# A change to a kernel

A Trainium2 kernel in Tile for eight cores. Each change is traced through the code before it is run; then its result is given, and at the end why.

## The inputs

From the reference program:

~~~python
D_MODEL = 1024
BATCH = 1
SEQ = 512
DEPTH = 1
CHUNK = 64
GMLP_BLOCK = 128
GMLP_GROUPS = 8
GMLP_WIDTH = D_MODEL
GMLP_GROUP_WIDTH = GMLP_WIDTH // GMLP_GROUPS
HEAD_DIM = 64
N_HEADS = D_MODEL // HEAD_DIM
N_KV_HEADS = 4
WINDOW = 128
WINDOW_CHUNKS = WINDOW // CHUNK
ATTN_WIDTH = N_HEADS * HEAD_DIM
KV_WIDTH = N_KV_HEADS * HEAD_DIM
IN_SPLITS = (GMLP_WIDTH, GMLP_WIDTH, ATTN_WIDTH, KV_WIDTH, KV_WIDTH, D_MODEL, D_MODEL)
IN_WIDTH = sum(IN_SPLITS)
N_GROUPS = 4
EXPERTS_PER_GROUP = 8
N_EXPERTS = N_GROUPS * EXPERTS_PER_GROUP
TOP_K = 2
D_EXPERT = D_MODEL // 2
EPS = 1e-6
NEG_INF = -1e30
kernel_name = "hybrid_gmlp_swa_hmoe_block"
_drawn_inputs = setup_float32
def setup_float32(seed: int = 0) -> dict:
    key = jax.random.key(0)
    ks = jax.random.split(key, 24)
    f32 = jnp.float32
    L = DEPTH
    def nrm(k, shape, scale):
        return jax.random.normal(k, shape, f32) * scale
    return {
        "x": nrm(ks[0], (BATCH, SEQ, D_MODEL), 1.0),
        "norm_mix_g": 1.0 + nrm(ks[1], (L, D_MODEL), 0.02),
        "w_in": nrm(ks[2], (L, D_MODEL, IN_WIDTH), D_MODEL ** -0.5),
        "gate_bias": nrm(ks[3], (L, 2 * D_MODEL), 0.1),
        "gmlp_ln_g": 1.0 + nrm(ks[4], (L, GMLP_WIDTH), 0.02),
        "gmlp_ln_b": nrm(ks[5], (L, GMLP_WIDTH), 0.02),
        "gmlp_w_s": nrm(ks[6], (L, GMLP_GROUPS, GMLP_BLOCK, GMLP_BLOCK), 0.5 * GMLP_BLOCK ** -0.5),
        "gmlp_b_s": 1.0 + nrm(ks[7], (L, GMLP_GROUPS, GMLP_BLOCK), 0.1),
        "attn_sinks": nrm(ks[8], (L, N_HEADS), 0.5),
        "w_branch_a": nrm(ks[9], (L, GMLP_WIDTH, D_MODEL), GMLP_WIDTH ** -0.5),
        "w_branch_b": nrm(ks[10], (L, ATTN_WIDTH, D_MODEL), ATTN_WIDTH ** -0.5),
        "w_out": nrm(ks[11], (L, D_MODEL, D_MODEL), D_MODEL ** -0.5),
        "norm_ffn_g": 1.0 + nrm(ks[12], (L, D_MODEL), 0.02),
        "w_router_group": nrm(ks[13], (L, D_MODEL, N_GROUPS), D_MODEL ** -0.5),
        "b_router_group": nrm(ks[14], (L, N_GROUPS), 0.01),
        "w_router_expert": nrm(ks[15], (L, D_MODEL, N_EXPERTS), D_MODEL ** -0.5),
        "b_router_expert": nrm(ks[16], (L, N_EXPERTS), 0.01),
        "w_gate": nrm(ks[17], (L, N_EXPERTS, D_MODEL, D_EXPERT), D_MODEL ** -0.5),
        "w_up": nrm(ks[18], (L, N_EXPERTS, D_MODEL, D_EXPERT), D_MODEL ** -0.5),
        "w_down": nrm(ks[19], (L, N_EXPERTS, D_EXPERT, D_MODEL), D_EXPERT ** -0.5),
        "norm_final_g": 1.0 + nrm(ks[20], (D_MODEL,), 0.02),
    }
def setup_float32(seed=0):
    import zlib
    import numpy as np
    out = dict(_drawn_inputs(seed))
    spreads = {}
    factors = {'gmlp_ln_g': 3.913,
     'gmlp_ln_b': 4.912,
     'attn_sinks': 3.509,
     'b_router_group': 4.166,
     'b_router_expert': 3.314,
     'norm_final_g': 2.95}
    for name, (base, spread) in spreads.items():
        noise = np.random.default_rng([zlib.crc32(name.encode()), seed]).standard_normal(out[name].shape)
        drawn = base * np.exp(spread * noise) if base else spread * noise
        out[name] = __import__('jax').numpy.asarray(drawn.astype(out[name].dtype))
    for name, factor in factors.items():
        out[name] = (out[name] * factor).astype(out[name].dtype)
    return out
def setup_inputs():
    return {k: jnp.asarray(v).astype(jnp.bfloat16) for k, v in setup_float32(0).items()}
~~~

## The kernel

This version passes the check below. Lines that stand in the diff are not repeated here, as marked.

~~~python
import numpy as np
import ml_dtypes
from concourse import mybir
import concourse.bass as bass
BF = mybir.dt.bfloat16
F32 = mybir.dt.float32
ACT = mybir.ActivationFunctionType
OP = mybir.AluOpType
AX = mybir.AxisListType
EPS = 1e-6
NEG = -1e30
CAP = 64
def input_shard_spec():
    E = ("core_a", "core_b", "hbm")
    C = ("core_a", "core_b")
    return {
        "gmlp_ln_g": (None, C),
        "gmlp_ln_b": (None, C),
        "gmlp_w_s": (None, C, None, None),
        "gmlp_b_s": (None, C, None),
        "attn_sinks": (None, C),
        "w_branch_a": (None, None, C),
        "w_branch_b": (None, None, C),
        "w_gate": (None, E, None, None),
        "w_up": (None, E, None, None),
        "w_down": (None, E, None, None),
    }
def _const_bf():
    p = np.arange(128)
    ident = np.eye(128)
    ltri = ((p[:, None] % 64) < (p[None, :] % 64)) * 1.0
    comb = ((p[:, None] % 64) == (p[None, :] % 64)) * 1.0
    ones = np.ones((128, 128))
    iota = np.broadcast_to(np.arange(1, CAP + 1), (128, CAP))
    return np.concatenate([ident, ltri, comb, ones, iota], 1).astype(ml_dtypes.bfloat16)
def _dist():
    i = np.arange(128)[:, None]
    j = np.arange(192)[None, :]
    dist = np.abs(i + 64 - j).astype(np.float32)
# ... lines 40 to 50 stand in the diff
    cbf_d = nc.inline_tensor(_const_bf(), name="const_bf")
    dist_d = nc.inline_tensor(_dist(), name="dist_tab")
    slope_d = nc.inline_tensor(_slopes(), name="slope_tab")
    V, S, P, T = nc.vector, nc.scalar, nc.gpsimd, nc.tensor
    dma = nc.sync.dma_start
    pid = nc.sync.partition_id()
    bit = nc.sync.snap(pid % 2)
# ... lines 58 to 63 stand in the diff
    with tc.sbuf_pool(name="sb", bufs=1) as sb, tc.psum_pool(name="ps", bufs=8) as psp:
        def tl(name, shape, dt=BF, tag=None, bufs=None):
            kw = {}
            if tag:
                kw["tag"] = tag
            if bufs:
                kw["bufs"] = bufs
            return sb.tile(shape, dt, name=name, **kw)
        def bank(name, shape=(128, 512), dt=F32):
            return psp.tile(list(shape), dt, name=name, tag="bank")
        st_all = tl("st_all", [128, 8, 12], F32)
        a_all = tl("a_all", [128, 8, 256])
        b_all = tl("b_all", [128, 8, 256])
        m_all = tl("m_all", [128, 8, 64])
        hn_all = tl("hn_all", [128, 8, 512])
        c_all = tl("c_all", [128, 8, 4], F32)
        y_all = [a_all, b_all]
        ho = hn_all[:].rearrange("p (j r) (u f) -> p j r u f", j=2, u=2)
        o_all = [ho[:, j].rearrange("p r u f -> p (r u) f") for j in range(2)]
        shared = dict(st=st_all, a=a_all, b=b_all, m=m_all, hn=hn_all, c=c_all,
                      y0=y_all[0], y1=y_all[1], o0=o_all[0], o1=o_all[1])
        bufs = [st_all, a_all, b_all, m_all, hn_all, c_all]
# ... lines 86 to 115 stand in the diff
        wqu = tl("wqu", [128, 2, 8, 256], tag="t8d")
        wq, wu = wqu[:, 0], wqu[:, 1]
# ... lines 118 to 137 stand in the diff
        wb = tl("wb", [128, 8, 256])
        dma(out=wa[:], in_=ins["w_branch_a"][0].rearrange("(k p) n -> p k n", p=128))
        dma(out=wb[:], in_=ins["w_branch_b"][0].rearrange("(k p) n -> p k n", p=128))
        xo = tl("xo", [128, 512])
        gf = tl("gf", [128, 512])
        gl = tl("gl", [128, 512])
        for hf in range(2):
            cs = slice(hf * 512, hf * 512 + 512)
            dma(out=xo[hf * 64:hf * 64 + 64, :], in_=xw.rearrange("(p r) d -> r p d", r=8)[bass.ds(pid, 1), :, cs].rearrange("o p d -> (o p) d"))
            dma(out=gf[hf * 64:hf * 64 + 64, :], in_=ins["norm_ffn_g"][0, cs].partition_broadcast(64))
            dma(out=gl[hf * 64:hf * 64 + 64, :], in_=ins["norm_final_g"][cs].partition_broadcast(64))
        wr = tl("wr", [128, 2, 4, 36])
        wrg = tl("wrg", [128, 2, 16])
        wre = tl("wre", [128, 2, 128])
        dma(out=wrg[:], in_=ins["w_router_group"][0].rearrange("(h p j) n -> p h (j n)", h=2, j=4))
        dma(out=wre[:], in_=ins["w_router_expert"][0].rearrange("(h p j) n -> p h (j n)", h=2, j=4))
        P.tensor_copy(wr[:, :, :, 0:4], wrg[:].rearrange("p h (j n) -> p h j n", j=4))
        P.tensor_copy(wr[:, :, :, 4:36], wre[:].rearrange("p h (j n) -> p h j n", j=4))
        br = tl("br", [128, 36])
        dma(out=br[:, 0:4], in_=ins["b_router_group"][0].partition_broadcast(128))
        last = dma(out=br[:, 4:36], in_=ins["b_router_expert"][0].partition_broadcast(128))
        wo = tl("wo", [128, 8, 1024], tag="t16")
        wor = ins["w_out"][0].rearrange("(k p) n -> p k n", p=128)
        pieces = [(wo[:, 2 * i:2 * i + 2, :], wor[:, 2 * i:2 * i + 2, :]) for i in range(4)]
        wge, wue = [], []
        for e in range(4):
            for nm, lst in (("w_gate", wge), ("w_up", wue)):
                t = tl(f"{nm}{e}", [128, 8, 512])
                src = ins[nm][0, e].rearrange("(k p) n -> p k n", p=128)
                pieces += [(t[:, 4 * i:4 * i + 4, :], src[:, 4 * i:4 * i + 4, :]) for i in range(2)]
                lst.append(t)
        state = {"next": 0, "last": last}
        def add_down():
            wd01 = tl("wd01", [128, 2, 4, 1024], tag="t16")
            wd2 = tl("wd2", [128, 4, 1024], tag="t8a")
            wd3 = tl("wd3", [128, 4, 1024], tag="t8e")
            wde = [wd01[:, 0], wd01[:, 1], wd2[:], wd3[:]]
            for e in (2, 3, 0, 1):
                src = ins["w_down"][0, e].rearrange("(k p) n -> p k n", p=128)
                for i in range(2):
                    pieces.append((wde[e][:, 2 * i:2 * i + 2, :], src[:, 2 * i:2 * i + 2, :]))
            return wde
        def release(point, after=None):
            n = dict(WINDOWS)[point]
            for i in range(n):
                if state["next"] >= len(pieces):
                    return
                dst, src = pieces[state["next"]]
                state["next"] += 1
                d = dma(out=dst, in_=src)
                tc.add_manual_dep(d.ins, state["last"].ins.name, ORD, reason="weights in order")
                if i == 0 and after is not None:
                    tc.add_manual_dep(d.ins, after.ins.name, DEP, reason="keep the queues free for an exchange")
                state["last"] = d
        release("start")
        nh = tl("nh", [128, 4], F32)
        P.memset(nh[:], -0.5)
        def rsqrt(out, in_, scale, n=1):
            t = tl(out.name + "_t", [128, n], F32)
            V.tensor_scalar(t[:], in_, scale, EPS, OP.mult, OP.add)
            P.tensor_tensor(out[:], t[:], nh[:, 0:n], OP.pow)
        with tc.collective(replica_groups=G, shared_outs=[t[:] for t in bufs], sems=len(shared)) as cc:
            sems = dict(zip(shared, cc.sems))
            def bcast(key, src, **kw):
                inc = cc.remote_dma_broadcast_einops(shared[key][:], src, remote_sem=sems[key], **kw)
                cc.wait_inc(sems[key], inc, acquire=[shared[key][:]])
# ... lines 204 to 232 stand in the diff
            for b in range(2):
# ... lines 234 to 242 stand in the diff
            uT = tl("uT", [128, 2, 256])
# ... lines 244 to 250 stand in the diff
                    for k in range(8):
# ... lines 252 to 292 stand in the diff
            wsT = tl("wsT", [128, 2, 128])
            V.tensor_copy(wsT[:], wsT_ps[:])
            V.memset(wsT[64:128, :, 0:64], 0.0)
            rs_ps = bank("rs_ps", [128, 2, 128])
# ... lines 297 to 303 stand in the diff
            for b in range(2):
                V.bn_aggr(mv[:, b, :], stx[:, :, b * 6:b * 6 + 6])
            rv = tl("rv", [128, 2], F32)
            rsqrt(rv, mv[:, :, 1], 1.0, 2)
            vn = tl("vn", [128, 2, 256])
            sv = bank("sv_ps", [128, 2, 2, 128])
            for b in range(2):
                V.tensor_scalar(vn[:, b, :], v_sb[:, b, :], mv[:, b, 0:1], rv[:, b:b + 1], OP.subtract, OP.mult)
# ... lines 312 to 351 stand in the diff
                t = tl(f"tg{i}", [128, 2, 256], F32)
                for c in range(2):
                    S.activation(t[:, c], gp[:, c], ACT.Tanh, bias=gbh[:, 2 * i + c:2 * i + c + 1], scale=0.5)
                tg.append(t)
            ya = bank("ya_ps", [128, 2, 256])
            yb = bank("yb_ps", [128, 2, 256])
            m1 = tl("m1", [128, 2, 256], F32, tag="t2", bufs=2)
            m2 = tl("m2", [128, 2, 256], F32, tag="t2", bufs=2)
            for yy, w, al, mm, t in ((ya, wa, a_all, m1, tg[0]), (yb, wb, b_all, m2, tg[1])):
                alv = al[:].rearrange("p (q s) (c t) -> p q c s t", s=2, c=2)
                for c in range(2):
                    for k in range(8):
                        T.matmul(yy[:, c, :], w[:, k, c * 128:(c + 1) * 128], alv[:, k // 2, k % 2], start=(k == 0), stop=(k == 7))
                mi = V.scalar_tensor_tensor(mm[:], t[:], 1.0, yy[:], OP.add, OP.mult)
            m_src = tl("m_src", [128, 8, 4, 16])
            V.tensor_tensor(m_src[:].rearrange("p s b i -> p b i s"), m1[:].rearrange("p c (b i s) -> p (c b) i s", b=2, s=8),
                            m2[:].rearrange("p c (b i s) -> p (c b) i s", b=2, s=8), OP.add)
            bcast("m", m_src[:].rearrange("p s b i -> p s (b i)"), **A2A)
            release("att_sent", after=mi)
            hp = bank("h_ps")
            mal = tl("mal", [128, 4, 4, 2, 16])
            mav = m_all[:].rearrange("p (c s) (b i) -> p c s b i", s=2, b=4)
            V.tensor_copy(mal[:, :, :, 0, :], mav[:, :, 0])
            S.copy(mal[:, :, :, 1, :], mav[:, :, 1])
            malf = mal[:].rearrange("p g (c b) s i -> p (g c) (b s i)", c=2)
            for k in range(8):
                for hf in range(2):
                    T.matmul(hp[hf * 64:hf * 64 + 64, :], malf[:, k, :], wo[:, k, hf * 512:hf * 512 + 512], start=(k == 0), stop=(k == 7))
            h = tl("h", [128, 512], F32)
            hi = V.scalar_tensor_tensor(h[:], hp[:], 0.5, xo[:], OP.mult, OP.add)
            release("m_sent", after=hi)
            def row_scale(src, name):
# ... lines 384 to 395 stand in the diff
            rh = row_scale(h[:], "nf")
            hg = tl("hg", [128, 512])
            V.tensor_tensor(hg[:], h[:], gf[:], OP.mult)
            hn = tl("hn", [128, 512])
            V.scalar_tensor_tensor(hn[:], h[:], rh[:], gf[:], OP.mult, OP.mult)
            bcast("hn", hn[:], **AG)
            hnT_ps = bank("hnT_ps", [128, 4, 128], BF)
            for j in range(4):
                T.transpose(hnT_ps[:, j, :], hg[:].rearrange("q (p j) -> q j p", j=4)[:, j, :], ident)
            hnT = tl("hnT", [128, 4, 128])
            V.tensor_copy(hnT[:], hnT_ps[:])
            lp = bank("l_ps", [128, 36])
            for d in range(2):
                for k in range(8):
                    hf, j = divmod(k, 4)
                    T.matmul(lp[d * 64:d * 64 + 64, :], hnT[:, j, hf * 64:hf * 64 + 64], wr[:, hf, j, :], start=(k == 0), stop=(k == 7))
            lg = tl("lg", [128, 36], F32)
            V.scalar_tensor_tensor(lg[:], lp[:], rh[:], br[:], OP.mult, OP.add)
            ngm = tl("ngm", [128, 1], F32)
            V.tensor_reduce(ngm[:], lg[:, 0:4], AX.X, OP.max, negate=True)
            ge = tl("ge", [128, 4], F32)
            gs = tl("gs", [128, 1], F32)
            S.activation(ge[:], lg[:, 0:4], ACT.Exp, bias=ngm[:], accum_out=gs[:])
            goff = tl("goff", [128, 4], F32)
            V.tensor_scalar(goff[:], lg[:, 0:4], ngm[:], 0.0, OP.add, OP.is_lt)
            el = tl("el", [128, 4, 8], F32)
            V.scalar_tensor_tensor(el[:], goff[:].unsqueeze(2).to_broadcast([128, 4, 8]), NEG,
                                   lg[:, 4:36].rearrange("p (g e) -> p g e", g=4), OP.mult, OP.add)
            elf = el[:].rearrange("p g e -> p (g e)")
            t8 = tl("t8", [128, 8], F32)
            V.max(t8[:], elf)
            nv1 = tl("nv1", [128, 1], F32)
            V.tensor_scalar(nv1[:], t8[:, 0:1], -1.0, None, OP.mult)
            ee = tl("ee", [128, 32], F32)
            S.activation(ee[:], elf, ACT.Exp, bias=nv1[:])
            se = tl("se", [128, 32], F32)
            ed = tl("ed", [128, 1], F32)
            V.scalar_tensor_tensor(se[:], elf, t8[:, 1:2], ee[:], OP.is_ge, OP.mult, accum_out=ed[:])
            V.tensor_tensor(ed[:], ed[:], gs[:], OP.mult)
            rd = tl("rd", [128, 1], F32)
            V.reciprocal(rd[:], ed[:])
            cw = tl("cw", [128, 32], F32)
            V.tensor_scalar(cw[:], se[:], rd[:], None, OP.mult)
            bcast("c", cw[:], rearrange="R p (S e) -> S p R e")
            cb = tl("cb", [128, 8, 4])
            ci = V.tensor_copy(cb[:], c_all[:])
            mk = tl("mk", [128, 8, 4])
            V.tensor_scalar(mk[:], c_all[:], 0.0, None, OP.is_gt)
            wde = add_down()
            release("c_sent", after=ci)
            pos = bank("pos_ps", [128, 8, 4])
# ... lines 447 to 469 stand in the diff
            for g in range(2):
                op_ = bank(f"ohT_ps{g}", [128, 8, 64], BF)
                for r in range(8):
                    T.transpose(op_[:, r, :], ohf[0:64, r, g * 128:(g + 1) * 128], ident[0:64, 0:64])
                V.tensor_copy(ohT[:, g], op_[:])
            sw_ps = bank("sw_ps", [128, 2, 4])
            for g in range(2):
                for r in range(8):
                    T.matmul(sw_ps[:, g, :], ohf[0:64, r, g * 128:(g + 1) * 128], cb[0:64, r, :], start=(r == 0), stop=(r == 7))
            sw = tl("sw", [128, 2], F32)
            for g in range(2):
                for q in range(2):
                    V.tensor_copy(sw[q * 64:q * 64 + 64, g:g + 1], sw_ps[q * 64:q * 64 + 64, g, 2 * g + q:2 * g + q + 1])
            hT = []
            for e in range(4):
                gu = bank(f"gu_ps{e}", [128, 2, 4, CAP])
                for i, w in enumerate((wge[e], wue[e])):
                    for n in range(4):
                        for k in range(8):
                            T.matmul(gu[:, i, n, :], w[:, k, n * 128:(n + 1) * 128], xe[:, k, e * CAP:(e + 1) * CAP], start=(k == 0), stop=(k == 7))
                sg = tl(f"sg{e}", [128, 4, CAP], F32, tag="sg", bufs=2)
                S.activation(sg[:], gu[:, 0], ACT.Silu)
                t = tl(f"hT{e}", [128, 4, CAP])
                V.tensor_tensor(t[:], sg[:], gu[:, 1], OP.mult)
                hT.append(t)
            ye = moe[:, 1].rearrange("p (j g f) -> p j g f", j=2, g=2)
            ysb = tl("ysb", [128, 2, 8, 256], tag="t8b")
            fp = bank("f_ps", [128, 2, 256])
            h2 = tl("h2", [128, 2, 256], F32, tag="t2", bufs=2)
            for j in range(2):
                for g in (1, 0):
                    yp = bank(f"ye_ps{j}{g}", [128, 2, 256])
                    for hf in range(2):
                        for n in range(4):
                            for q in range(2):
                                e = 2 * g + q
                                c0 = hf * 512 + j * 256
                                T.matmul(yp[q * 64:q * 64 + 64, hf, :], hT[e][:, n, :], wde[e][:, n, c0:c0 + 256], start=(n == 0), stop=(n == 3))
                    V.tensor_scalar(ye[:, j, g, :], yp[:].rearrange("p h f -> p (h f)"), sw[:, g:g + 1], None, OP.mult)
                for rp in range(4):
                    yp = bank(f"y_ps{j}{rp}", [128, 2, 256])
                    for ri in range(2):
                        for g in (1, 0):
                            for hf in range(2):
                                T.matmul(yp[hf * 64:hf * 64 + 64, ri, :], ohT[:, g, rp * 2 + ri, :], ye[:, j, g, hf * 256:hf * 256 + 256], start=(g == 1), stop=(g == 0))
                    if rp % 2:
                        S.copy(ysb[:, j, 2 * rp:2 * rp + 2, :], yp[:])
                    else:
                        V.tensor_copy(ysb[:, j, 2 * rp:2 * rp + 2, :], yp[:])
                bcast(f"y{j}", ysb[:, j], **A2A)
            hv = h[:].rearrange("p (j f) -> p j f", j=2)
            for j in range(2):
                for r in range(8):
                    T.matmul(fp[:, j, :], ident, y_all[j][:, r, :], start=(r == 0), stop=(r == 7))
                V.tensor_tensor(h2[:, j, :], fp[:, j, :], hv[:, j, :], OP.add)
            rl = row_scale(h2[:].rearrange("p j f -> p (j f)"), "nl")
            outv = outs[0][0].rearrange("(p r) f -> p r f", r=8)
            for j in range(2):
                on = tl(f"on{j}", [128, 256])
                V.scalar_tensor_tensor(on[:], h2[:, j, :], rl[:], gl[:, j * 256:(j + 1) * 256], OP.mult, OP.mult)
                bcast(f"o{j}", on[:], **AG)
                for hf in range(2):
                    c0 = hf * 512 + j * 256
                    dma(out=outv[:, :, c0:c0 + 256], in_=o_all[j][hf * 64:hf * 64 + 64])
~~~

## The check

Each version is built for the chip and then run in the instruction-level simulator with its race detector on. The run must end, and the outputs must be finite and agree with the reference within bounds. A version can fail by a data race, a semaphore race, a deadlock, NaN or inf, wrong values, a read of memory that it has not written, or a refusal by the build. The simulator fills memory that was never written with NaN and refuses most reads of bytes that still belong to an earlier tile. Tile gives a tile its slot at its first write; tiles of one tag take their slots in the order in which the code first writes them, while other ready work may be reordered; a deadlock over slots is found when the kernel is built.

## Change 1, to the kernel above

~~~diff
--- before.py
+++ after.py
@@ -40,11 +40,13 @@
     valid = np.where(i < 64, j < 128, j >= 64)
     d = np.where(valid, dist, 1e32)
     first = np.where(j < 64, 1e32, d)
-    t = np.stack([np.stack([first, d], 1), np.stack([d, d], 1)])
+    def pair(t):
+        return np.concatenate([t[:, 64:], t[:, :64], t[:, :64], t[:, 64:]], 1)
+    t = np.stack([np.stack([pair(first), pair(d)], 1), np.stack([pair(d), pair(d)], 1)])
     return t.astype(ml_dtypes.bfloat16)
 def _slopes():
     return -np.power(2.0, -8.0 * (np.arange(16) + 1) / 16).astype(np.float32).reshape(4, 4)
-WINDOWS = [("start", 8), ("att_sent", 3), ("m_sent", 3), ("c_sent", 99)]
+WINDOWS = [("start", 12), ("att_sent", 3), ("m_sent", 3), ("c_sent", 99)]
 def kernel(tc, ins, outs):
     nc = tc.nc
     G = [list(range(8))]
@@ -58,6 +60,8 @@
     cg = nc.sync.snap(pid // 2)
     pidv = nc.vector.partition_id()
     bitv = nc.vector.snap(pidv % 2)
+    pidp = nc.gpsimd.partition_id()
+    bitp = nc.gpsimd.snap(pidp % 2)
     w_in = ins["w_in"]
     DEP = mybir.DependencyInfo(mybir.DependencyClass.Sync, mybir.DependencyReason.DATA)
     ORD = mybir.DependencyInfo(mybir.DependencyClass.NoSync, mybir.DependencyReason.DATA)
@@ -86,30 +90,26 @@
         wz = tl("wz", [128, 512])
         V.memset(wz[:], 0.0)
         wj = tl("wj", [128, 8], F32)
-        S.activation(wj[:], wz[:, 0:8], ACT.Gelu)
         warm = bank("warm")
         def warm_pe(n):
             for _ in range(n):
                 T.matmul(warm[:], wz[:, 0:128], wz[:], start=True, stop=True)
         x_sb = tl("x_sb", [128, 3, 1024], tag="t8a")
         xw = ins["x"][0]
+        adma = nc.scalar.dma_start
+        cbf = tl("cbf", [128, 512 + CAP])
+        sm = tl("sm", [8, 128])
+        sm2 = tl("sm2", [8, 128])
+        adma(out=cbf[:], in_=cbf_d[:, :])
+        adma(out=sm[:], in_=ins["norm_mix_g"][0].rearrange("(k p) -> k p", p=128))
+        S.activation(wj[:], wz[:, 0:8], ACT.Gelu)
         for b in range(2):
             dma(out=x_sb[:, 1 + b, :], in_=xw[bass.ds(bit * 256 + b * 128, 128), :])
-        cbf = tl("cbf", [128, 512 + CAP])
-        dma(out=cbf[:], in_=cbf_d[:, :])
         ident = cbf[:, 0:128]
         ltri = cbf[:, 128:256]
         comb = cbf[:, 256:384]
         ones = cbf[:, 384:512]
         iota = cbf[:, 512:512 + CAP]
-        sm = tl("sm", [16, 128])
-        dma(out=sm[0:8, :], in_=ins["norm_mix_g"][0].rearrange("(k p) -> k p", p=128))
-        gbv = ins["gate_bias"][0].rearrange("(r p) -> r p", p=128)
-        dma(out=sm[8:10, :], in_=gbv[bass.ds(cg * 2, 2), :])
-        dma(out=sm[10:12, :], in_=gbv[bass.ds(cg * 2 + 8, 2), :])
-        dma(out=sm[12:14, :], in_=ins["gmlp_ln_g"][0].rearrange("(r p) -> r p", p=128))
-        dma(out=sm[14:16, :], in_=ins["gmlp_ln_b"][0].rearrange("(r p) -> r p", p=128))
-        dma(out=x_sb[:, 0, :], in_=xw[bass.ds((2 - bit) * 128, 128), :])
         def wcols(t, off, n):
             return dma(out=t, in_=w_in[0, :, bass.ds(off, n)].rearrange("(k p) n -> p k n", p=128))
         wv = tl("wv", [128, 8, 320], tag="t5")
@@ -118,20 +118,26 @@
         wk = tl("wk", [128, 8, 128])
         wgg = tl("wgg", [128, 2, 8, 256], tag="t8e")
         wcols(wv[:, :, 0:256], cg * 256 + 1024, 256)
+        dma(out=x_sb[:, 0, :], in_=xw[bass.ds((2 - bit) * 128, 128), :])
         wcols(wk[:, :, 0:64], cg * 64 + 3072, 64)
-        wcols(wv[:, :, 256:320], cg * 64 + 3328, 64)
         wcols(wq, cg * 256 + 2048, 256)
-        dd = tl("dd", [128, 2, 192])
+        dd = tl("dd", [128, 2, 384])
         dma(out=dd[:], in_=dist_d[bass.ds(bit, 1)].rearrange("o p b j -> (o p) b j"))
         sk = tl("sk", [128, 4])
         dma(out=sk[:], in_=ins["attn_sinks"][0].partition_broadcast(128))
         nsl = tl("nsl", [128, 4], F32)
         dma(out=nsl[:], in_=slope_d[bass.ds(cg, 1)].rearrange("o h -> (o h)").partition_broadcast(128))
+        wcols(wv[:, :, 256:320], cg * 64 + 3328, 64)
         wcols(wu, cg * 256, 256)
         ws = tl("ws", [128, 2, 128])
         dma(out=ws[:], in_=ins["gmlp_w_s"][0].rearrange("g i j -> i g j"))
         bs = tl("bs", [128, 2, 128])
         dma(out=bs[:], in_=ins["gmlp_b_s"][0].partition_broadcast(128))
+        gbv = ins["gate_bias"][0].rearrange("(r p) -> r p", p=128)
+        dma(out=sm2[0:2, :], in_=gbv[bass.ds(cg * 2, 2), :])
+        dma(out=sm2[2:4, :], in_=gbv[bass.ds(cg * 2 + 8, 2), :])
+        dma(out=sm2[4:6, :], in_=ins["gmlp_ln_g"][0].rearrange("(r p) -> r p", p=128))
+        dma(out=sm2[6:8, :], in_=ins["gmlp_ln_b"][0].rearrange("(r p) -> r p", p=128))
         wcols(wgg[:, 0], cg * 256 + 3584, 256)
         wcols(wgg[:, 1], cg * 256 + 4608, 256)
         wa = tl("wa", [128, 8, 256])
@@ -204,29 +210,32 @@
                 return cc.last_trigger
             A2A = dict(rearrange="R p S f -> S p R f")
             AG = dict(repeat="R p f -> S p R f")
-            warm_pe(7)
-            smt_ps = bank("smt_ps", [128, 16], BF)
-            T.transpose(smt_ps[:], sm[:], ident[0:16, 0:16])
-            smt = tl("smt", [128, 16], F32)
-            V.tensor_copy(smt[:], smt_ps[:])
-            gbh = tl("gbh", [128, 4], F32)
-            V.tensor_scalar(gbh[:], smt[:, 8:12], 0.5, None, OP.mult)
-            gmix = smt[:, 0:8]
+            warm_pe(4)
+            smt_ps = bank("smt_ps", [128, 8], BF)
+            T.transpose(smt_ps[:], sm[:], ident[0:8, 0:8])
+            gmix = tl("gmix", [128, 8], F32)
+            V.tensor_copy(gmix[:], smt_ps[:])
+            combf = tl("combf", [128, 128], F32)
+            P.tensor_copy(combf[:], comb)
             ss = tl("ss", [128, 3], F32)
-            xs = tl("xs", [128, 3, 1024], tag="t8b")
+            rx = [tl(f"rx{b}", [128, 1], F32) for b in range(3)]
+            drh = tl("drh", [128, 3, 128])
+            drl = tl("drl", [128, 3, 128])
             xT = tl("xT", [128, 8, 384])
-            for b in (1, 2, 0):
+            def transpose_block(b):
                 sq = tl(f"sq{b}", [128, 1024], tag="sq", bufs=1)
                 S.activation(sq[:], x_sb[:, b, :], ACT.Square, accum_out=ss[:, b:b + 1])
-                r = tl(f"r{b}", [128, 1], F32)
-                rsqrt(r, ss[:, b:b + 1], 1.0 / 1024)
-                V.tensor_scalar(xs[:, b, :], x_sb[:, b, :], r[:], None, OP.mult)
                 tp = bank(f"xt_ps{b}", [128, 8, 128], BF)
                 for k in range(8):
-                    T.transpose(tp[:, k, :], xs[:, b, k * 128:(k + 1) * 128], ident)
+                    T.transpose(tp[:, k, :], x_sb[:, b, k * 128:(k + 1) * 128], ident)
                 V.tensor_tensor(xT[:, :, b * 128:(b + 1) * 128], tp[:],
-                                gmix.unsqueeze(2).to_broadcast([128, 8, 128]), OP.mult)
-                warm_pe(2)
+                                gmix[:].unsqueeze(2).to_broadcast([128, 8, 128]), OP.mult)
+                rsqrt(rx[b], ss[:, b:b + 1], 1.0 / 1024)
+            def diag_r(b):
+                V.tensor_scalar(drh[:, b, :], ident, rx[b][:], None, OP.mult)
+                V.scalar_tensor_tensor(drl[:, b, :], ident, rx[b][:], drh[:, b, :], OP.mult, OP.subtract)
+            transpose_block(1)
+            transpose_block(2)
             v_sb = tl("v_sb", [128, 2, 256])
             va_sb = tl("va_sb", [128, 3, 64])
             st = tl("st", [128, 12], F32)
@@ -234,9 +243,18 @@
                 vp = bank(f"v_ps{b}", [128, 256])
                 for k in range(8):
                     T.matmul(vp[:], xT[:, k, (b + 1) * 128:(b + 2) * 128], wv[:, k, 0:256], start=(k == 0), stop=(k == 7))
-                S.activation(v_sb[:, b, :], vp[:], ACT.Gelu)
+                S.activation(v_sb[:, b, :], vp[:], ACT.Gelu, scale=rx[b + 1][:])
                 V.bn_stats(st[:, b * 6:b * 6 + 6], v_sb[:, b, :])
             bcast("st", st[:], **AG)
+            transpose_block(0)
+            for b in range(3):
+                diag_r(b)
+            rb_ps = bank("rb_ps", [128, 384])
+            T.matmul(rb_ps[:], ones, drh[:].rearrange("p b t -> p (b t)"), start=True, stop=False)
+            T.matmul(rb_ps[:], ones, drl[:].rearrange("p b t -> p (b t)"), start=False, stop=True)
+            rB = tl("rB", [128, 384], F32)
+            S.copy(rB[:], rb_ps[:])
+            rB2 = rB[:, 128:384].unsqueeze(1).to_broadcast([128, 2, 256])
             V.tensor_copy(wk[:, :, 64:128], wk[:, :, 0:64])
             kT = tl("kT", [128, 320])
             qT = tl("qT", [128, 2, 256])
@@ -244,7 +262,7 @@
             kp = bank("k_ps", [128, 320])
             for k in range(8):
                 T.matmul(kp[:], wk[:, k, :], xT[:, k, 64:384], start=(k == 0), stop=(k == 7))
-            V.tensor_copy(kT[:], kp[:])
+            V.tensor_tensor(kT[:], kp[:], rB[:, 64:384], OP.mult)
             def proj(w, name, rhs):
                 pp = bank(name, [128, 2, 256])
                 for c in range(2):
@@ -252,41 +270,94 @@
                         T.matmul(pp[:, c, :], w[:, k, c * 128:(c + 1) * 128], rhs(k), start=(k == 0), stop=(k == 7))
                 return pp
             qp = proj(wq, "q_ps", lambda k: xT[:, k, 128:384])
-            V.tensor_scalar(qT[:], qp[:], 0.125, None, OP.mult)
-            sink = tl("sink", [128, 8], F32)
-            V.tensor_copy(sink[:].rearrange("p (h b) -> p h b", h=4), sk[:].unsqueeze(2).to_broadcast([128, 4, 2]))
-            sc = tl("sc", [128, 8, 192], F32, tag="t6")
+            V.scalar_tensor_tensor(qT[:], qp[:], 0.125, rB2, OP.mult, OP.mult)
+            tbb = tl("tbb", [128, 2, 2, 2, 384], tag="t6")
+            tbh, tbl = tbb[:, 0], tbb[:, 1]
             for c in range(2):
-                sp = [bank(f"s_ps{c}{h}", [128, 2, 192]) for h in range(2)]
+                for h in range(2):
+                    n = c * 2 + h
+                    ds = dd[:, :, h * 192:h * 192 + 192]
+                    th = tbh[:, c, :, h * 192:h * 192 + 192]
+                    P.tensor_scalar(th, ds, nsl[:, n:n + 1], None, OP.mult)
+                    tf = tl(f"tf{n}", [128, 2, 192], F32, tag="sq", bufs=1)
+                    P.tensor_scalar(tf[:], ds, nsl[:, n:n + 1], None, OP.mult)
+                    P.tensor_tensor(tbl[:, c, :, h * 192:h * 192 + 192], tf[:], th, OP.subtract)
+            nsink = tl("nsink", [128, 4], F32)
+            V.tensor_scalar(nsink[:], sk[:], -1.0, None, OP.mult)
+            sp = [[None, None], [None, None]]
+            pr = tl("pr", [128, 2, 2, 384])
+            mx = tl("mx", [128, 8], F32)
+            nmx = tl("nmx", [128, 8], F32)
+            es = tl("es", [128, 8], F32)
+            den = tl("den", [128, 8], F32)
+            rden = tl("rden", [128, 8], F32)
+            for c in range(2):
+                for b in range(2):
+                    s_ = bank(f"s_ps{c}{b}", [128, 384])
+                    sp[c][b] = s_
+                    T.matmul(s_[:], ident, tbh[:, c, b, :], start=True, stop=False)
+                    T.matmul(s_[:], ident, tbl[:, c, b, :], start=False, stop=False)
                 for b in range(2):
                     for h in range(2):
                         hs = slice(h * 64, h * 64 + 64)
-                        T.matmul(sp[h][:, b, :], qT[hs, c, b * 128:(b + 1) * 128], kT[hs, b * 128:b * 128 + 192], start=True, stop=True)
-                for h in range(2):
-                    n = c * 2 + h
-                    V.scalar_tensor_tensor(sc[:, 2 * n:2 * n + 2, :], dd[:], nsl[:, n:n + 1], sp[h][:], OP.mult, OP.add)
+                        m0, p0 = (0, 128) if h == 0 else (256, 192)
+                        q_ = qT[hs, c, b * 128:(b + 1) * 128]
+                        T.matmul(sp[c][b][:, m0:m0 + 128], q_, kT[hs, b * 128 + 64:b * 128 + 192], start=False, stop=False)
+                        T.matmul(sp[c][b][:, p0:p0 + 64], q_, kT[hs, b * 128:b * 128 + 64], start=False, stop=(h == 1))
+                for b in range(2):
+                    n = c * 4 + b * 2
+                    V.tensor_reduce(mx[:, n:n + 2], sp[c][b][:].rearrange("p (h j) -> p h j", h=2), AX.X, OP.max)
+                    V.scalar_tensor_tensor(nmx[:, n:n + 2], mx[:, n:n + 2], -1.0, nsink[:, 2 * c:2 * c + 2], OP.mult, OP.min)
+                    V.tensor_tensor(es[:, n:n + 2], nmx[:, n:n + 2], nsink[:, 2 * c:2 * c + 2], OP.subtract)
+                if c == 0:
+                    up = proj(wu, "u_ps", lambda k: xT[:, k, 128:384])
+                    uf = tl("uf", [128, 2, 256], F32, tag="t2", bufs=2)
+                    V.tensor_tensor(uf[:], up[:], rB2, OP.mult)
+                    S.activation(uT[:], uf[:], ACT.Gelu)
             vap = bank("va_ps", [128, 3, 64])
             for b in range(3):
                 for k in range(8):
                     T.matmul(vap[:, b, :], xT[:, k, b * 128:(b + 1) * 128], wv[:, k, 256:320], start=(k == 0), stop=(k == 7))
-            S.copy(va_sb[:], vap[:])
-            up = proj(wu, "u_ps", lambda k: xT[:, k, 128:384])
-            S.activation(uT[:], up[:], ACT.Gelu)
-            mx = tl("mx", [128, 8], F32)
-            V.tensor_reduce(mx[:], sc[:], AX.X, OP.max)
-            nmx = tl("nmx", [128, 8], F32)
-            V.tensor_tensor(mx[:], mx[:], sink[:], OP.max)
-            V.tensor_scalar(nmx[:], mx[:], -1.0, None, OP.mult)
-            es = tl("es", [128, 8], F32)
-            V.tensor_tensor(es[:], sink[:], mx[:], OP.subtract)
-            S.activation(es[:], es[:], ACT.Exp)
-            pr = tl("pr", [128, 8, 192])
-            den = tl("den", [128, 8], F32)
-            for n in range(8):
-                S.activation(pr[:, n, :], sc[:, n, :], ACT.Exp, bias=nmx[:, n:n + 1], accum_out=den[:, n:n + 1])
-            V.tensor_tensor(den[:], den[:], es[:], OP.add)
-            rden = tl("rden", [128, 8], F32)
-            V.reciprocal(rden[:], den[:])
+                V.tensor_scalar(va_sb[:, b, :], vap[:, b, :], rx[b][:], None, OP.mult)
+            va2_ps = bank("va2_ps", [64, 2, 64])
+            T.matmul(va2_ps[:], ident[64:128, 64:128], va_sb[64:128, 0:2, :], start=True, stop=True)
+            va2 = tl("va2", [64, 2, 64])
+            V.tensor_copy(va2[:], va2_ps[:])
+            def softmax(c):
+                n = c * 4
+                for b in range(2):
+                    for h in range(2):
+                        i = n + b * 2 + h
+                        S.activation(pr[:, c, b, h * 192:h * 192 + 192], sp[c][b][:, h * 192:h * 192 + 192], ACT.Exp,
+                                     bias=nmx[:, i:i + 1], accum_out=den[:, i:i + 1])
+                S.activation(es[:, n:n + 4], es[:, n:n + 4], ACT.Exp)
+                V.tensor_tensor(den[:, n:n + 4], den[:, n:n + 4], es[:, n:n + 4], OP.add)
+                V.reciprocal(rden[:, n:n + 4], den[:, n:n + 4])
+                for b in range(2):
+                    for h in range(2):
+                        i = n + b * 2 + h
+                        pv = pr[:, c, b, h * 192:h * 192 + 192]
+                        V.tensor_scalar(pv, pv, rden[:, i:i + 1], None, OP.mult)
+            att = bank("att_ps", [128, 2, 256])
+            def values(c):
+                for b in range(2):
+                    ptp = bank(f"pt_ps{c}{b}", [128, 3, 128], BF)
+                    for i in range(3):
+                        T.transpose(ptp[:, i, :], pr[:, c, b, i * 128:(i + 1) * 128], ident)
+                    pt = tl(f"pt{c}{b}", [128, 3, 128], tag="pt", bufs=2)
+                    (V.tensor_copy if b == 0 else S.copy)(pt[:], ptp[:])
+                    for h in range(2):
+                        o = att[h * 64:h * 64 + 64, c, b * 128:(b + 1) * 128]
+                        T.matmul(o, va_sb[:, b + 1, :], pt[:, 2 * h, :], start=True, stop=False)
+                        lp_ = va2[:, b, :] if h == 0 else va_sb[64:128, b, :]
+                        T.matmul(o, lp_, pt[h * 64:h * 64 + 64, 1, :], start=False, stop=True)
+            softmax(0)
+            smt2_ps = bank("smt2_ps", [128, 8], BF)
+            T.transpose(smt2_ps[:], sm2[:], ident[0:8, 0:8])
+            smt = tl("smt", [128, 8], F32)
+            V.tensor_copy(smt[:], smt2_ps[:])
+            gbh = tl("gbh", [128, 4], F32)
+            V.tensor_scalar(gbh[:], smt[:, 0:4], 0.5, None, OP.mult)
             wsT_ps = bank("wsT_ps", [128, 2, 128], BF)
             for g in range(2):
                 T.transpose(wsT_ps[:, g, :], ws[:, g, :], ident)
@@ -297,7 +368,7 @@
             T.matmul(rs_ps[:], ones, wsT[:], start=True, stop=True)
             ebias = tl("ebias", [128, 2, 128], F32)
             for g in range(2):
-                V.scalar_tensor_tensor(ebias[:, g, :], rs_ps[:, g, :], smt[:, 14 + g:15 + g], bs[:, g, :], OP.mult, OP.add)
+                V.scalar_tensor_tensor(ebias[:, g, :], rs_ps[:, g, :], smt[:, 6 + g:7 + g], bs[:, g, :], OP.mult, OP.add)
             stx = tl("stx", [128, 4, 12], F32)
             V.tensor_copy(stx[:], st_all[:].rearrange("p (c s) f -> p s c f", s=2)[:, bass.ds(bitv, 1)].rearrange("p o c f -> p (o c) f"))
             mv = tl("mv", [128, 2, 2], F32)
@@ -312,40 +383,38 @@
                 for g in range(2):
                     T.matmul(sv[:, g, b, :], vn[:, b, g * 128:(g + 1) * 128], wsT[:, g, :], start=True, stop=True)
             svs = tl("svs", [128, 2, 2, 128], F32, tag="t2", bufs=2)
-            a_src = tl("a_src", [128, 8, 2, 128], tag="t5")
+            a_src = tl("a_src", [128, 4, 2, 2, 128], tag="t5")
             for g in range(2):
-                V.scalar_tensor_tensor(svs[:, g], sv[:, g], smt[:, 12 + g:13 + g],
+                V.scalar_tensor_tensor(svs[:, g], sv[:, g], smt[:, 4 + g:5 + g],
                                        ebias[:, g, :].unsqueeze(1).to_broadcast([128, 2, 128]), OP.mult, OP.add)
-            V.tensor_tensor(a_src[:, 0:2].rearrange("p b g t -> p g b t"), svs[:],
+            V.tensor_tensor(a_src[:, 0].rearrange("p b g t -> p g b t"), svs[:],
                             uT[:].rearrange("p g (b t) -> p g b t", b=2), OP.mult)
-            def replicate(src):
-                f = src[:].rearrange("p (q s) c t -> p q (s c t)", s=2)
-                V.tensor_copy(f[:, 1:4, :], f[:, 0:1, :].to_broadcast([128, 3, 512]))
-                return src[:].rearrange("p s c t -> p s (c t)")
-            bcast("a", replicate(a_src), **A2A)
-            att = bank("att_ps", [128, 2, 256])
-            for n in range(8):
-                V.tensor_scalar(pr[:, n, :], pr[:, n, :], rden[:, n:n + 1], None, OP.mult)
+            def replicate(src, c=slice(0, 2)):
+                f = src[:, :, :, c].rearrange("p q s c t -> p q (s c t)") if c == slice(0, 2) else src[:, :, :, c]
+                n = len(f.shape)
+                if n == 3:
+                    V.tensor_copy(f[:, 1:3], f[:, 0:1].to_broadcast([128, 2, 512]))
+                    S.copy(f[:, 3], f[:, 0])
+                else:
+                    for q in (1, 2):
+                        V.tensor_copy(f[:, q], f[:, 0])
+                    S.copy(f[:, 3], f[:, 0])
+            def flat(src):
+                return src[:].rearrange("p q s c t -> p (q s) (c t)")
+            replicate(a_src)
+            bcast("a", flat(a_src), **A2A)
+            att_src = tl("att_src", [128, 4, 2, 2, 128], tag="t8a")
             for c in range(2):
-                for b in range(2):
-                    ptp = bank(f"pt_ps{c}{b}", [128, 2, 2, 128], BF)
-                    for h in range(2):
-                        n = (c * 2 + h) * 2 + b
-                        T.transpose(ptp[:, h, 1, :], pr[:, n, 64:192], ident)
-                        T.transpose(ptp[64:128, h, 0, :], pr[:, n, 0:64], ident)
-                    pt = tl(f"pt{c}{b}", [128, 2, 2, 128], tag="pt", bufs=2)
-                    V.tensor_copy(pt[:, :, 1, :], ptp[:, :, 1, :])
-                    S.copy(pt[64:128, :, 0, :], ptp[64:128, :, 0, :])
-                    for h in range(2):
-                        o = att[h * 64:h * 64 + 64, c, b * 128:(b + 1) * 128]
-                        T.matmul(o, va_sb[:, b + 1, :], pt[:, h, 1, :], start=True, stop=False)
-                        T.matmul(o, va_sb[64:128, b, :], pt[64:128, h, 0, :], start=False, stop=True)
-            att_src = tl("att_src", [128, 8, 2, 128])
-            S.copy(att_src[:, 0:2].rearrange("p b c t -> p c b t"), att[:].rearrange("p c (b t) -> p c b t", b=2))
-            bcast("b", replicate(att_src), **A2A)
+                if c == 1:
+                    softmax(1)
+                values(c)
+                S.copy(att_src[:, 0, :, c, :], att[:, c].rearrange("p (b t) -> p b t", b=2))
+                replicate(att_src, c)
+            bcast("b", flat(att_src), **A2A)
             xG = tl("xG", [128, 8, 2, 128], tag="t8b")
-            V.tensor_copy(xG[:, :, 0, :], xT[:, :, bass.ds((1 - bitv) * 128, 128)])
-            V.tensor_copy(xG[:, :, 1, :], xT[:, :, bass.ds(bitv * 256, 128)])
+            for i, off in enumerate(((1 - bitp) * 128, bitp * 256)):
+                P.tensor_tensor(xG[:, :, i, :], xT[:, :, bass.ds(off, 128)],
+                                rB[:, bass.ds(off, 128)].unsqueeze(1).to_broadcast([128, 8, 128]), OP.mult)
             tg = []
             for i in range(2):
                 gp = proj(wgg[:, i], f"g_ps{i}", lambda k: xG[:, k])
@@ -384,12 +453,8 @@
                 sqj = tl(name + "_sq", [128, 512], tag="sq", bufs=1)
                 s1 = tl(name + "_s1", [128, 1], F32)
                 S.activation(sqj[:], src, ACT.Square, accum_out=s1[:])
-                s1h = tl(name + "_s1h", [128, 2])
-                V.tensor_copy(s1h[:, 0:1], s1[:])
-                V.tensor_tensor(s1h[:, 1:2], s1[:], s1h[:, 0:1], OP.subtract)
                 sp = bank(name + "_ps", [128, 1])
-                T.matmul(sp[:], comb, s1h[:, 0:1], start=True, stop=False)
-                T.matmul(sp[:], comb, s1h[:, 1:2], start=False, stop=True)
+                T.matmul(sp[:], combf[:], s1[:], start=True, stop=True)
                 rr = tl(name + "_r", [128, 1], F32)
                 rsqrt(rr, sp[:], 1.0 / 1024)
                 return rr
@@ -447,23 +512,22 @@
             T.matmul(pos[:].rearrange("p r e -> p (r e)"), ltri[0:64, :], mk[0:64].rearrange("p r e -> p (r e)"), start=True, stop=False)
             for r in range(7):
                 T.matmul(pos[:, r + 1:, :], ones[0:64, :], mk[0:64, r:r + 1, :].to_broadcast([64, 7 - r, 4]), start=False, stop=(r == 6))
-            psel = tl("psel", [128, 8, 4], F32)
+            psel = tl("psel", [128, 8, 4])
             V.scalar_tensor_tensor(psel[:], pos[:], 1.0, mk[:], OP.add, OP.mult)
             moe = tl("moe", [128, 2, 2048], tag="t8d")
             oh = moe[:, 0].rearrange("p (r e s) -> p r e s", r=8, e=4)
             ohf = moe[:, 0].rearrange("p (r q) -> p r q", r=8)
             for r in range(8):
                 V.tensor_tensor(oh[:, r], psel[:, r].unsqueeze(2).to_broadcast([128, 4, CAP]),
-                                iota.unsqueeze(1).to_broadcast([128, 4, CAP]), OP.is_equal)
+                                                       iota.unsqueeze(1).to_broadcast([128, 4, CAP]), OP.is_equal)
             xe = tl("xe", [128, 8, 256], tag="t6")
             xp = [[bank(f"xe_ps{j2}{hf}", [128, 2, 256]) for hf in range(2)] for j2 in range(2)]
+            for r in range(8):
+                for j in range(4):
+                    for hf in range(2):
+                        hs = slice(hf * 64, hf * 64 + 64)
+                        T.matmul(xp[j // 2][hf][:, j % 2, :], hn_all[hs, r, j * 128:(j + 1) * 128], ohf[hs, r, :], start=(r == 0), stop=(r == 7))
             for j2 in range(2):
-                for jj in range(2):
-                    j = j2 * 2 + jj
-                    for r in range(8):
-                        for hf in range(2):
-                            hs = slice(hf * 64, hf * 64 + 64)
-                            T.matmul(xp[j2][hf][:, jj, :], hn_all[hs, r, j * 128:(j + 1) * 128], ohf[hs, r, :], start=(r == 0), stop=(r == 7))
                 V.tensor_copy(xe[:, 2 * j2:2 * j2 + 2, :], xp[j2][0][:])
                 S.copy(xe[:, 4 + 2 * j2:6 + 2 * j2, :], xp[j2][1][:])
             ohT = tl("ohT", [128, 2, 8, 64])
~~~

### Trace

1. Hunks, in order.
- `_dist` widens to 384 columns through `pair`; the "start" window goes 8 to 12.
- `bitp` is added on gpsimd. `cbf` and `sm` load on the scalar queue, `sm` is split into `sm`/`sm2`, and loads are reordered.
- The prologue transposes raw `x_sb`; row scales become `rx`, `drh`, `drl`, `rb_ps`, `rB`.
- Scores: bias tables `tbb` (t6), `tf` (sq), four banks `s_ps{c}{b}`, `uf` (t2).
- Values: `va2`, `softmax(c)`, `values(c)`, `pt`.
- `a_src`/`att_src` are reshaped, with `att_src` in t8a; `xG` is built on gpsimd.
- `row_scale` uses one fp32 matmul with `combf`.
- MoE: `psel` becomes bf16, and the `xe` matmul loop is reordered over banks `xp[j2][hf]`.

2. Loads. `sm2` rows 0:2 and 2:4 are gate bias, 4:6 ln_g, 6:8 ln_b. After transposing, `gbh` reads `smt[:, 0:4]`, `svs` reads 4+g and `ebias` reads 6+g, so the indices agree. `ident` for the first transpose comes from `cbf`, written by `adma(out=cbf[:], ...)` earlier. The start window of 12 takes 4 `wo` pieces and 8 gate/up pieces; windows total 18 of 20 before `add_down`. Only `wo` is tagged among those, and it is first in t16. This closes.

3. Row scales. Does `rB` hold r per token? `drh` is diag(r) rounded to bf16, `drl` is the residual, and `ones` sums over partitions, so column t becomes r(t). The first matmul starts over 384 columns and the second accumulates on the same columns. `kT` uses `rB[:, 64:384]`, `qT` and `uf` use `rB2` (128:384), and `v_sb` uses the per-partition scale `rx[b + 1]`. `va_sb` uses `rx[b]`, and `xG` takes the same dynamic columns from `xT` and `rB`. Pool reads only SBUF there. This closes.

4. Scores layout. `pair` gives main(128), prev(64), prev(64), main(128). With h=0, m0=0 and p0=128; with h=1, m0=256 and p0=192. These match `pair`. `tbb` is hi/lo, c, b, 384, which is 6144 bytes. The `ident` matmul with start=True covers all 384 columns, so later start=False matmuls find their bits set. Masked entries stay near -1e32 times the slope: finite, and Exp gives 0. `nmx` is min(-mx, -sink) and `es` is sink minus the maximum. The arithmetic closes.

5. Does the score loop put different row tiles into one bank? For c=0, b=0, h=0, `qT[0:64]` writes `sp[0][0]` columns 0:128 and 128:192. Next, h=1 with `qT[64:128]` writes columns 256:384 and 192:256 of the same bank and partitions. The removed code kept `sp[h]` per row tile. The Trainium skill's PSUM page says that writes from different row tiles into one bank and quadrant can collide, even though TensorE starts in program order. On silicon this is a hazard. Whether the simulator's detector models two writes on one engine is not settled by the printed lines, so it stays possible rather than certain.

6. Values. `pt` column block 1 holds h=0 prev on partitions 0:64 and h=1 prev on 64:128. For h=0 `lp_` is `va2`, the copy of `va_sb[64:128]` moved to partitions 0:64 by `ident[64:128, 64:128]`; for h=1 it is `va_sb[64:128, b]`. Partitions of both operands agree. Each `o` group opens and finishes before another starts on the same quadrants, so a later start clears only finished bits. This closes.

7. Tags. `sq`: sq1, sq2, sq0, tf0 to tf3, then row_scale, each last accessed before the next first write. `t2`: uf, svs, m1, m2, h2 over two slots; `uf` is read by Gelu and `svs` by the a_src product before their slots recur. `t8a`: x_sb, att_src, wd2. `t5`: wv then a_src, with `vap` reading wv earlier. Banks: around `values(0)` the long holders are s10, s11, att and sv, plus a few short ones, under eight. No cycle shows.

8. `a_src`/`att_src`. Slice q=0 is written, then q=1,2 by Vector and q=3 by Scalar. For int c, `f` has four dims and takes the per-q branch. `flat` gives (q s)(c t), the earlier layout. All bytes are written before `bcast`. `row_scale` multiplies fp32 `combf` by fp32 `s1`, both written. `psel` in bf16 is exact for the slots 1 to 64 that `iota` holds. These close.

9. The `xe` loop. `xp[j2][hf]` is [128, 2, 256] fp32: 2048 bytes, exactly one bank, whose two column halves are separate groups jj = j % 2. The new order is r, j, hf with `start=(r == 0)`. Does a second start inside an open bank matter? The Trainium skill's PSUM page states that a first_mm clears the bits of the whole bank over the written quadrants, not only its own columns.
Trip r=0, hf=0: j=0 starts on `xp[0][0][:, 0]`, writes 256 columns and sets their bits. j=1 starts on `xp[0][0][:, 1]`, clears all 512 columns' bits on all four quadrants, and sets only columns 256:512. j=2 and j=3 do the same in `xp[1][0]`.
Trip r=1: j=0 has start=False and finds clear bits, so it overwrites the r=0 sum and sets the bits. j=1 finds set bits and adds.
Middle trip r=4: both halves add. Last trip r=7: both add and stop. hf=1 repeats this in its own banks.
So the j=0 and j=2 halves hold r=1..7 only. The removed order finished all r for jj=0 before starting jj=1, so its second clear was harmless.

10. Effect. `ohf[hs, r]` selects tokens by r, so an expert slot filled by an r=0 token gets zero in features from j=0 and j=2 of both hf: half of its 1024 inputs. The next lines copy `xp` into `xe`, and gate and up multiply it. About one token in eight gets an FFN output computed from half of its normalised vector. The data are finite, since an overwrite leaves r=1's product, which is zero in those slots. `h2` adds the result, and the final norm gain of about 2.95 carries it out. No later line restores the missing term.

11. Weighing. By the PSUM page, the lost r=0 contribution follows on every schedule, because TensorE writes land in issue order. On a chip it gives finite, clearly wrong outputs. The row-tile sharing in the scores comes earlier but counts only if the detector models it. The forecast is wrong values, with a bank conflict as the second possibility.

Verdict before the run: it gives wrong values (chance of passing: 9 in 100).

### Result

The version failed with a data race.

~~~text
concourse.bass_interp.WorkerRaceCondition: Worker process crashed during simulation: 1 (exit code 1), 3 (exit code 1), 7 (exit code 1), 8 (exit code 1)
Worker 1 raised bass_rust.PsumBankConflict: PSUM bank conflict (core 0): PE WRITE(s_ps00_357) and the earlier PE WRITE(s_ps00_357) both use PSUM bank 6, partitions 0-31, and nothing orders them: the earlier instruction is PE instruction #158 and engine PE is only synchronized with PE instructions through #142. PSUM collision: two Tensor Engine matmuls from different row tiles (stationary operands at SBUF partitions 0 and 64, tiling mode 64x128) write the same PSUM bank quadrant (partitions 0-127 and 0-127) without ordering. The PE array runs different row tiles of one tiling mode concurrently; [cut]
Prior Instruction I-364 :  PE Matmult out=[dt.float32@s_ps00_357_set+128:[[384, 128], [1, 64]]] in=[dt.bfloat16@kT_301_set:[[320, 64], [1, 64]], dt.bfloat16@qT_302_set:[[512, 64], [1, 128]]] start_tensor_calc=False stop_tensor_calc=False tile_size=(64, 128) tile_position=(0, 0) ldweights=False  layer=timed_kernel
Current Instruction I-365 :  PE Matmult out=[dt.float32@s_ps00_357_set+256:[[384, 128], [1, 128]]] in=[dt.bfloat16@kT_301_set+20544:[[320, 64], [1, 128]], dt.bfloat16@qT_302_set+32768:[[512, 64], [1, 128]]] start_tensor_calc=False stop_tensor_calc=False tile_size=(64, 128) tile_position=(64, 0) ldweights=False  layer=timed_kernel
Prior Instruction Traceback:
File "kernel.py", line 306, in kernel
T.matmul(sp[c][b][:, p0:p0 + 64], q_, kT[hs, b * 128:b * 128 + 64], start=False, stop=(h == 1))
Current Instruction Traceback:
File "kernel.py", line 305, in tile_own_1f03d3006
~~~

## Trying a fix

Step 5 found this: I-364 reads `kT` and `qT` from partition 0, I-365 from partition 64, and both write `s_ps00_357`. The cut message calls them different row tiles. Scores need one row tile per bank. Step 9 names a second fault, the `xe` starts, mended too.

~~~diff
--- before.py
+++ after.py
@@ -258,5 +258,5 @@
             V.tensor_copy(wk[:, :, 64:128], wk[:, :, 0:64])
             kT = tl("kT", [128, 320])
-            qT = tl("qT", [128, 2, 256])
+            qT = tl("qT", [128, 2, 2, 256], tag="t8b")
             uT = tl("uT", [128, 2, 256])
             kp = bank("k_ps", [128, 320])
@@ -271,5 +271,8 @@
                 return pp
             qp = proj(wq, "q_ps", lambda k: xT[:, k, 128:384])
-            V.scalar_tensor_tensor(qT[:], qp[:], 0.125, rB2, OP.mult, OP.mult)
+            for h in range(2):
+                hs = slice(h * 64, h * 64 + 64)
+                V.memset(qT[64 - h * 64:128 - h * 64, h], 0.0)
+                V.scalar_tensor_tensor(qT[hs, h], qp[hs], 0.125, rB[hs, 128:384].unsqueeze(1).to_broadcast([64, 2, 256]), OP.mult, OP.mult)
             tbb = tl("tbb", [128, 2, 2, 2, 384], tag="t6")
             tbh, tbl = tbb[:, 0], tbb[:, 1]
@@ -300,9 +303,8 @@
                 for b in range(2):
                     for h in range(2):
-                        hs = slice(h * 64, h * 64 + 64)
                         m0, p0 = (0, 128) if h == 0 else (256, 192)
-                        q_ = qT[hs, c, b * 128:(b + 1) * 128]
-                        T.matmul(sp[c][b][:, m0:m0 + 128], q_, kT[hs, b * 128 + 64:b * 128 + 192], start=False, stop=False)
-                        T.matmul(sp[c][b][:, p0:p0 + 64], q_, kT[hs, b * 128:b * 128 + 64], start=False, stop=(h == 1))
+                        q_ = qT[:, h, c, b * 128:(b + 1) * 128]
+                        T.matmul(sp[c][b][:, m0:m0 + 128], q_, kT[:, b * 128 + 64:b * 128 + 192], start=False, stop=False)
+                        T.matmul(sp[c][b][:, p0:p0 + 64], q_, kT[:, b * 128:b * 128 + 64], start=False, stop=(h == 1))
                 for b in range(2):
                     n = c * 4 + b * 2
@@ -523,9 +525,10 @@
             xe = tl("xe", [128, 8, 256], tag="t6")
             xp = [[bank(f"xe_ps{j2}{hf}", [128, 2, 256]) for hf in range(2)] for j2 in range(2)]
-            for r in range(8):
-                for j in range(4):
-                    for hf in range(2):
-                        hs = slice(hf * 64, hf * 64 + 64)
-                        T.matmul(xp[j // 2][hf][:, j % 2, :], hn_all[hs, r, j * 128:(j + 1) * 128], ohf[hs, r, :], start=(r == 0), stop=(r == 7))
+            for jj in range(2):
+                for r in range(8):
+                    for j in (jj, jj + 2):
+                        for hf in range(2):
+                            hs = slice(hf * 64, hf * 64 + 64)
+                            T.matmul(xp[j // 2][hf][:, j % 2, :], hn_all[hs, r, j * 128:(j + 1) * 128], ohf[hs, r, :], start=(r == 0), stop=(r == 7))
             for j2 in range(2):
                 V.tensor_copy(xe[:, 2 * j2:2 * j2 + 2, :], xp[j2][0][:])
~~~

Zeros in the other head's half let every score matmul span 128 partitions and add exactly nothing from that half, so no score bank sees two row tiles. The widened `qT` takes 2048 bytes in `t8b`, unused until `xG`, so it adds no space; `xG` now waits for the scores. In `xe` each bank finishes one group before the next starts. A fault later in attention, hidden until now, is the main risk, and outweighs the slot's. Chance of passing: 80 in 100.

The patched version passed the check.

The run confirms that the score conflict is gone and that the values are within bounds; the patched version was not run on a chip. The patch gives up the chance for the h=0 and h=1 matmuls to overlap in two row tiles, holds `xG` for the scores, and splits the change's r-outermost `xe` loop by `jj`. No run tested the `xe` hunk alone.

## Why change 1 failed

The rule is in the message and in the Trainium skill's PSUM page: different row tiles may not write one bank quadrant at the same time, and software must order them. Disjoint columns do not help. The version before the change kept `sp[h]`, one bank per row tile; the change indexed the bank by b.

The chip has the fault too: that page reports a measured collision, error 1004 at four or more columns per matmul, for two row tiles of one tiling mode in one bank and quadrant.

The trace in hindsight. Step 5 found the very pair and cited the page, then left it as only possible: "Whether the simulator's detector models two writes on one engine is not settled by the printed lines". The check runs the race detector and fails a version for a data race, and the page says "it's up to software to ensure synchronization". Step 11 then ranked step 9's finding above it, although the scores run earlier. Its reason, that TensorE writes land in issue order, holds for step 9's banks, since each `xp[j2][hf]` takes one row tile; it does not order the two row tiles that write an `s_ps` bank.

Steps 9 and 10 describe a second fault, which the failing run stopped too early to show. The patched version removes it by looping over `jj` outside r, so each bank's first column half has all eight r terms before the second half's start clears the bits. Step 9's arithmetic of lost r=0 terms for j=0 and j=2 agrees with the PSUM page.

To carry over. When a change re-indexes PSUM tiles, list for each bank the start partitions of the operands, and the output partitions, of every matmul that writes it; different row tiles of one tiling mode, such as starts of 0 and 64 with 64 partitions each, that write one bank and quadrant with no ordering can collide, even on disjoint columns.
